# A change to a kernel

A Trainium2 kernel in raw Bass for eight cores. Each change is traced through the code before it is run; then its result is given, and at the end why.

## The inputs

From the reference program:

~~~python
D_MODEL = 1024
BATCH = 8
SEQ = 2048
DEPTH = 1
DEC_BATCH = 128
DEC_SEQ = 1
PAST_LEN = 16384
PAGE_SIZE = 128
POOL_WINDOWS = (2, 4, 8, 16)
N_POOL_GROUPS = len(POOL_WINDOWS)
POOL_WIDTH = D_MODEL // 2
POOL_GROUP = POOL_WIDTH // N_POOL_GROUPS
POOL_STATE = max(POOL_WINDOWS) - 1
GMLP_WIDTH = D_MODEL // 2
N_GMLP_GROUPS = 4
GMLP_GROUP = GMLP_WIDTH // N_GMLP_GROUPS
CHUNK = 128
D_FF = -(-8 * D_MODEL // (3 * 256)) * 256
IN_WIDTH = POOL_WIDTH + 2 * GMLP_WIDTH + 2 * D_MODEL
EPS = 1e-6
kernel_name = "pool_gmlp_gated_hybrid_step"
def setup_inputs(seed: int = 0) -> dict:
    key = jax.random.key(seed)
    ks = jax.random.split(key, 20)
    f32 = jnp.float32
    def nrm(k, shape, scale):
        return jax.random.normal(k, shape, f32) * scale
    def gain(k, shape):
        return 1.0 + 0.02 * jax.random.normal(k, shape, f32)
    return {
        "x_prompt": nrm(ks[0], (BATCH, SEQ, D_MODEL), 1.0),
        "x_sample": nrm(ks[1], (DEC_BATCH, DEC_SEQ, D_MODEL), 1.0),
        "state_pool": nrm(ks[2], (DEPTH, DEC_BATCH, POOL_STATE, POOL_WIDTH), 1.0),
        "w_in": nrm(ks[3], (DEPTH, D_MODEL, IN_WIDTH), D_MODEL ** -0.5),
        "g_mix": gain(ks[4], (DEPTH, D_MODEL)),
        "w_pool": nrm(ks[5], (DEPTH, N_POOL_GROUPS, POOL_GROUP, POOL_GROUP), POOL_GROUP ** -0.5),
        "s_pool": gain(ks[6], (DEPTH, POOL_WIDTH)),
        "w_s": nrm(ks[7], (DEPTH, N_GMLP_GROUPS, CHUNK, CHUNK), CHUNK ** -0.5),
        "b_s": gain(ks[8], (DEPTH, N_GMLP_GROUPS, CHUNK)),
        "g_v": gain(ks[9], (DEPTH, GMLP_WIDTH)),
        "w_pool_out": nrm(ks[10], (DEPTH, POOL_WIDTH, D_MODEL), POOL_WIDTH ** -0.5),
        "w_gmlp_out": nrm(ks[11], (DEPTH, GMLP_WIDTH, D_MODEL), GMLP_WIDTH ** -0.5),
        "w_out": nrm(ks[12], (DEPTH, D_MODEL, D_MODEL), D_MODEL ** -0.5),
        "g_ffn": gain(ks[13], (DEPTH, D_MODEL)),
        "w_gate": nrm(ks[14], (DEPTH, D_MODEL, D_FF), D_MODEL ** -0.5),
        "w_up": nrm(ks[15], (DEPTH, D_MODEL, D_FF), D_MODEL ** -0.5),
        "w_down": nrm(ks[16], (DEPTH, D_FF, D_MODEL), D_FF ** -0.5),
        "g_final": gain(ks[17], (D_MODEL,)),
    }
~~~

## The kernel

This version passes the check below. Parts that the changes do not touch are left out, as marked.

~~~python
import numpy as np
from contextlib import ExitStack
import concourse.bass as bass
import concourse.mybir as mybir
from concourse.bass_utils import run_bass_kernel_spmd
F32 = mybir.dt.float32
BF16 = mybir.dt.bfloat16
AF = mybir.ActivationFunctionType
ALU = mybir.AluOpType
D = 1024
DFF = 2816
NF = DFF // 128
SEQ = 2048
NSMP = 16
NCORES = 8
TPS = 1024
NSUP = SEQ // TPS
TW = TPS + NSMP
EPS = 1e-6
NSLOT = 4
SLOT_ELEMS = 4096
NBANK = 8
ENGS = ('sp', 'pool', 'act', 'dve', 'pe')
def _wblocks():
    out = []
    for cb in (2, 0, 1):
        out.append([('w_in', 8, cb * 512, 512)])
    for q in range(4):
        out.append([('w_in', 8, 1536 + q * 256, 256), ('w_in', 8, 2560 + q * 256, 256)])
        out.append([('w_po', 4, q * 256, 256), ('w_go', 4, q * 256, 256)])
    for half in range(2):
        out.append([('w_out', 8, half * 512, 512)])
    for j in range(NF // 2):
        out.append([('w_gate', 8, j * 256, 256), ('w_up', 8, j * 256, 256)])
    for (f0, nf) in ((0, 6), (6, 8), (14, 8)):
        for half in range(2):
            out.append([('w_down%d' % f0, nf, half * 512, 512)])
    return out
WBLOCKS = _wblocks()
WPIECE = [4096 if i < 2 else 1024 for i in range(len(WBLOCKS))]
WTOT = 128 * sum(k * m for blk in WBLOCKS for (_, k, _, m) in blk)
class Prog:
    def __init__(self):
        self.streams = {e: [] for e in ENGS}
        self.seq = {e: 0 for e in ENGS}
        self.waited = {e: {} for e in ENGS}
        self.lw = {}
        self.rd = {}
        self.dcnt = {}
    def _deps(self, eng, reads, writes):
        deps = []
        for r in reads:
            t = self.lw.get(r)
            if t is not None:
                deps.append(t)
        for w in writes:
            t = self.lw.get(w)
            if t is not None:
                deps.append(t)
            deps.extend(self.rd.get(w, ()))
        need = {}
        for (sk, val, peng) in deps:
            if peng == 'pe' and eng == 'pe':
                continue
            if self.waited[eng].get(sk, 0) >= val:
                continue
            if need.get(sk, 0) < val:
                need[sk] = val
        for sk, val in need.items():
            self.waited[eng][sk] = val
        return list(need.items())
    def _commit(self, tok, reads, writes):
        for r in reads:
            self.rd.setdefault(r, []).append(tok)
        for w in writes:
            self.lw[w] = tok
            self.rd[w] = []
    def op(self, eng, fn, reads=(), writes=()):
        waits = self._deps(eng, reads, writes)
        self.seq[eng] += 1
        sk = 'E_' + eng
        tok = (sk, self.seq[eng], eng)
        self._commit(tok, reads, writes)
        self.streams[eng].append((waits, fn, sk, 1))
        return tok
    def dma(self, q, fn, sk, reads=(), writes=()):
        waits = self._deps(q, reads, writes)
        self.dcnt[sk] = self.dcnt.get(sk, 0) + 16
        tok = (sk, self.dcnt[sk], None)
        self._commit(tok, reads, writes)
        self.streams[q].append((waits, fn, sk, 16))
        return tok
    def wait_all(self, eng, sks):
        waits = [(sk, self.dcnt[sk]) for sk in sks if self.dcnt.get(sk, 0) > 0]
        self.streams[eng].append((waits, None, None, 0))
    def sem_keys(self):
        keys = ['E_' + e for e in ('pool', 'act', 'dve', 'pe')]
        keys += sorted(self.dcnt.keys())
        return keys
    def run(self, eng, e, sems):
        for (waits, fn, sk, inc) in self.streams[eng]:
            for (wk, val) in waits:
                e.wait_ge(sems[wk], val)
            if fn is None:
                continue
            ins = fn(e)
            ins.then_inc(sems[sk], inc)
def build_nc():
    nc = bass.Bass("TRN2", target_bir_lowering=False)
    def din(name, shape):
        return nc.dram_tensor(name, list(shape), F32, kind="ExternalInput").ap()
    def dout(name, shape):
        return nc.dram_tensor(name, list(shape), F32, kind="ExternalOutput").ap()
    xp = din("xp", [SEQ, D])
    xs = din("xs", [NSMP, D])
    st = din("st", [NSMP * 15, 512])
    wpk = din("wpk", [1, WTOT])
    rows = din("rows", [1, 2048])
    w_pool = din("w_pool", [4, 128, 128])
# ... lines 120 to 135 left out
    with es:
        def sb(name, shape, dt):
            return es.enter_context(nc.sbuf_tensor(name, list(shape), dt))
        def ps(name, shape, dt):
            return es.enter_context(nc.psum_tensor(name, list(shape), dt))
        xbuf = sb("xbuf", [128, 9, D], F32)
        hT = sb("hT", [128, 8, TW], BF16)
        ovl = sb("ovl", [128, 25408], BF16)
        AB = sb("AB", [128, 2, 16 + TPS], F32)
# ... lines 145 to 150 left out
        AB_RES = [('ab', a_, k_) for a_ in range(2) for k_ in ('h', 0, 1, 2)]
        SHR_RES = ['t1', 't2'] + [('gab', a_, b_) for a_ in range(2) for b_ in range(2)]
        xstage_res = [AB_RES, AB_RES, SHR_RES, SHR_RES]
        ring = sb("ring", [128, NSLOT, SLOT_ELEMS], BF16)
        gmix_rep = sb("gmix_rep", [128, D], F32)
        gffn_rep = sb("gffn_rep", [128, D], F32)
# ... lines 157 to 175 left out
        NCOL = 96
# ... lines 177 to 198 left out
        actT = ovl[:, 0:NF * TW].rearrange("p (f t) -> p f t", f=NF)
        PS = [ps("ps%d" % i, [128, 512], F32) for i in range(NBANK)]
        PSB = [p[:, :].bitcast(BF16).rearrange("p (k t) -> p k t", k=8) for p in PS]
        P = Prog()
        state = {'bank': 0, 'col': 0, 'hb': 0, 'yo': 0, 'ft': 0, 'ga': 0, 'cp': 0, 'jk': 0, 'yb': 0}
        held = set()
        def bank():
            while True:
                b = state['bank']
                state['bank'] = (b + 1) % NBANK
                if b not in held:
                    return b
        def newcol():
            c = state['col']
            state['col'] += 1
            assert c < NCOL
            return c
        def nxt(key, n):
            v = state[key]
            state[key] = (v + 1) % n
            return v
        def slot_view(slot, off, k, m):
            return ring[:, slot, off:off + k * m].rearrange("p (k m) -> p k m", k=k)
        offs = []
        o_ = 0
        for blk in WBLOCKS:
            e_ = sum(k * m for (_, k, _, m) in blk)
            offs.append((o_, e_))
            o_ += 128 * e_
        blocks = offs * NSUP
        carry = {}
        rstate = {'issued': 0, 'next': 0}
        def ring_issue(j, after=()):
            slot = j % NSLOT
            off, ne = blocks[j]
            pc = WPIECE[j % len(WBLOCKS)]
            dst = ring[:, slot, 0:ne].rearrange("p (c e) -> p c e", e=pc)
            src = wpk[0:1, off:off + 128 * ne].rearrange("o (c p e) -> p (o c) e", p=128, e=pc)
            P.dma('pool',
                  (lambda e, dst=dst, src=src: e.dma_start(out=dst, in_=src)),
                  'w%d' % slot, reads=list(after), writes=[('ring', slot, 0), ('ring', slot, 1)])
            rstate['issued'] = j + 1
        def ring_next():
            j = rstate['next']
            rstate['next'] += 1
            assert j < rstate['issued']
            slot = j % NSLOT
            return j, slot, [('ring', slot, 0), ('ring', slot, 1)]
        def ring_release(j):
            if j + NSLOT < len(blocks):
                assert rstate['issued'] == j + NSLOT
                ring_issue(j + NSLOT)
        cres = []
        def cdma(q, dst, src, res, noncontig=False, own=None):
            def fn(e, dst=dst, src=src):
                if noncontig:
                    with nc.allow_non_contiguous_dma(reason="tiny constant"):
                        return e.dma_start(out=dst, in_=src)
                return e.dma_start(out=dst, in_=src)
            if own is not None:
                P.dma(q, fn, own, reads=(), writes=[res])
                return
            sk = {'sp': 'cst', 'act': 'csta', 'pool': 'cstp'}[q]
            P.dma(q, fn, sk, reads=(), writes=[res])
            cres.append((sk, res))
        def xload(sidx, slot, after=()):
            R = 128 if slot < 8 else NSMP
            src = xp[sidx * TPS + slot * 128:sidx * TPS + (slot + 1) * 128, :] if slot < 8 else xs[:, :]
            P.dma('sp', (lambda e: e.dma_start(out=xbuf[:R, slot, :], in_=src)),
                  'x%d' % slot, reads=list(after), writes=[('x', slot, 0), ('x', slot, 1)])
        cdma('act', ybuf[0:1, 0:2, :], rows.rearrange("o (a c) -> o a c", a=2), ('ybuf', 0), own='c_rows')
        P.lw[('ybuf', 1)] = P.lw[('ybuf', 0)]
        xload(0, 0)
        xload(0, 8)
        xload(0, 1)
        for slot in range(2, 8):
            xload(0, slot)
        cdma('pool', ident_b[:, :], c_ident[:, :], 'ident_b', own='c_idb')
        ring_issue(0, after=[('x', 1, 0)])
        def late_pool_consts():
            ring_issue(1)
            cdma('pool', ws_nat[:, :, :], w_s.rearrange("g i j -> i g j"), 'ws_nat', own='c_wsnat')
            cdma('pool', wpool_b[:, :, :], w_pool.rearrange("g c d -> c g d"), 'wpool', own='c_wpool')
            cdma('pool', bs_row[:, :], b_s[0:1, :], 'bs_row', own='c_bsrow')
        def late_sp_consts():
            cdma('sp', gffn_rep[:, :], g_ffn[0:1, :].partition_broadcast(128), 'gffn', own='c_gffn')
            cdma('sp', gfin_rep[:, :], g_fin[0:1, :].partition_broadcast(128), 'gfin', own='c_gfin')
            P.dma('sp', lambda e: e.dma_start(out=nps[:, 0:14, :], in_=st3[:, 1:15, :]), 'omisc')
        def mid_sp_consts():
            def cd(dst, src, res):
                P.dma('sp', lambda e: e.dma_start(out=dst, in_=src), 'c_' + res, reads=[('ring', 1, 0)], writes=[res])
            cd(invcnt[:, :, :], c_invcnt.rearrange("p (g t) -> p g t", g=4), 'invcnt')
            cd(mask_f[:, :], c_mask[:, :], 'mask_f')
            cd(stb[:, 0, :], st[0:120, :], 'stb')
            cd(stb[:, 1, :], st[120:240, :], 'stb1')
            cd(sel[:, :, :, :], c_sel.rearrange("p (h g t) -> p h g t", h=2, g=4), 'sel')
            cd(spT[:, :], s_pool[:, :], 'spT')
            cd(ident_f[:, :], c_ident[:, :], 'ident_f')
        P.op('dve', lambda e: e.memset(mhalf[:, :], -0.5), writes=['mhalf'])
        P.op('dve', lambda e: e.memset(ones_f[:, :], 1.0), writes=['ones_f'])
        P.op('dve', lambda e: e.memset(ones_b[:, :], 1.0), writes=['ones_b'])
        P.op('act', lambda e: e.activation(out=tmp16[:, 0:1], in_=mhalf[:, 0:1], func=AF.Gelu_apprx_tanh),
             reads=['mhalf'], writes=['tmp16'])
        P.op('dve', lambda e: e.memset(ss[:, :], 0.0), writes=[('ss', c) for c in range(NCOL)])
        def mm_group(out, lhs_fn, rhs_fn, n):
            def fn(e):
                ins = None
                for i in range(n):
                    ins = e.matmul(out=out, lhsT=lhs_fn(i), rhs=rhs_fn(i), start=(i == 0), stop=(i == n - 1))
                return ins
            return fn
        def mm_quads(b, lhs_fn, rhs_fn, n):
            def fn(e):
                ins = None
                for i in range(n):
                    j = i % 4
                    ins = e.matmul(out=PS[b][32 * j:32 * j + NSMP, :], lhsT=lhs_fn(i), rhs=rhs_fn(i),
                                   start=(i < 4), stop=(i >= n - 4), tile_position=(0, 32 * j))
                return ins
            return fn
        def add_quads(b, dst, dst_res, first):
            for j in range(4):
                src = PS[b][32 * j:32 * j + NSMP, :]
                if j == 0 and first:
                    P.op('dve', lambda e, src=src: e.tensor_copy(out=dst, in_=src), writes=[dst_res, ('ps', b)])
                else:
                    P.op('dve', lambda e, src=src: e.tensor_tensor(out=dst, in0=dst, in1=src, op=ALU.add),
                         reads=[dst_res], writes=[dst_res, ('ps', b)])
        def rstd_stages(src_ap, R, width, src_res, ms_eng='dve'):
            k = newcol()
            def st_sq():
                ji = nxt('jk', 2)
                P.op('act', lambda e: e.activation(out=junk[:R, ji, 0:width], in_=src_ap, func=AF.Square,
                                                   accum_out=ss[:R, k:k + 1]),
                     reads=list(src_res), writes=[('ss', k), ('junk', ji)])
            def st_rs():
                P.op(ms_eng, lambda e: e.tensor_scalar(out=ms[:R, k:k + 1], in0=ss[:R, k:k + 1],
                                                      scalar1=1.0 / width, scalar2=EPS,
                                                      op0=ALU.mult, op1=ALU.add),
                     reads=[('ss', k)], writes=[('ms', k)])
                P.op('pool', lambda e: e.tensor_tensor(out=rs[:R, k:k + 1], in0=ms[:R, k:k + 1],
                                                       in1=mhalf[:R, 0:1], op=ALU.pow),
                     reads=[('ms', k), 'mhalf'], writes=[('rs', k)])
            return k, st_sq, st_rs
        def rstd_chain(src_ap, R, width, src_res):
            k, a, b = rstd_stages(src_ap, R, width, src_res)
            a()
            b()
            return k
        def norm_stages(slot, R, col0, grep, gres, by_dma=False, src=None, src_res=None, copy_eng='act'):
            xres = [('x', slot, 0), ('x', slot, 1)] if src_res is None else list(src_res)
            xsrc = xbuf[:R, slot, :] if src is None else src
            k, st_sq, st_rs = rstd_stages(xsrc, R, D, xres, ms_eng=('pool' if copy_eng == 'dve' else 'dve'))
            box = {}
            def st_h():
                hi = nxt('hb', 3)
                box['hi'] = hi
                P.op('dve', lambda e: e.scalar_tensor_tensor(out=hb[:R, hi, :], in0=xsrc,
                                                             scalar=rs[:R, k:k + 1], in1=grep[:R, :],
                                                             op0=ALU.mult, op1=ALU.mult),
                     reads=xres + [('rs', k), gres] + (['gmix2'] if gres == 'gmix' else []), writes=[('hb', hi)])
            def st_tr():
                hi = box['hi']
                dst = hT[:, :, col0:col0 + R]
                if by_dma:
                    P.dma('sp', (lambda e: e.dma_start_transpose(out=dst, in_=hb[:R, hi, :])), 'tr%d' % hi,
                          reads=[('hb', hi)], writes=[('hT', slot, 0), ('hT', slot, 1)])
                    return
                b = bank()
                def trf(e):
                    ins = None
                    for kc in range(8):
                        ins = e.transpose(out=PSB[b][:, kc, :R], in_=hb[:R, hi, kc * 128:(kc + 1) * 128],
                                          identity=ident_b[:R, :R])
                    return ins
                P.op('pe', trf, reads=[('hb', hi), 'ident_b'], writes=[('ps', b)])
                src = PSB[b][:, :, :R]
                def st_cp():
                    if copy_eng == 'dve':
                        P.op('dve', lambda e: e.tensor_copy(out=dst, in_=src),
                             writes=[('hT', slot, 0), ('hT', slot, 1), ('ps', b)])
                    else:
                        P.op('act', lambda e: e.activation(out=dst, in_=src, func=AF.Copy),
                             writes=[('hT', slot, 0), ('hT', slot, 1), ('ps', b)])
                if copy_eng == 'dve':
                    held.add(b)
                    box['cp'] = lambda: (held.discard(b), st_cp())
                else:
                    st_cp()
            def st_copy():
                box['cp']()
# ... lines 390 to 392 left out
        def pipeline(steps, lags):
            n = len(steps)
            for i in range(n + max(lags)):
                for si in range(len(lags)):
                    t = i - lags[si]
                    if 0 <= t < n:
                        steps[t][si]()
        def hT_res(tl):
            r = []
            for t in tl:
                r += [('hT', t, 0), ('hT', t, 1)]
            return r
        def ws_prep():
            wb_ = bank()
            def ws_tr(e):
                ins = None
                for g in range(4):
                    ins = e.transpose(out=PSB[wb_][:, g, :], in_=ws_nat[:, g, :], identity=ident_b[:, :])
                return ins
            P.op('pe', ws_tr, reads=['ws_nat', 'ident_b'], writes=[('ps', wb_)])
            for g in range(4):
                P.op('dve', lambda e, g=g: e.tensor_tensor(out=wsT[:, g, :], in0=PSB[wb_][:, g, :], in1=mask_f[:, :],
                                                           op=ALU.mult),
                     reads=['mask_f'], writes=[('wsT', g), ('ps', wb_)])
        row_later = []
        def row_bcast(lo, n, dst, res, eng):
            b = bank()
            src = ybuf[0:1, lo // 1024, lo % 1024:lo % 1024 + n]
            P.op('pe', mm_group(PS[b][:, 0:n], lambda i: ones_f[0:1, :], lambda i: src, 1),
                 reads=[('ybuf', lo // 1024), 'ones_f'], writes=[('ps', b)])
            def cp():
                held.discard(b)
                P.op('dve', lambda e: e.tensor_copy(out=dst, in_=PS[b][:, 0:n]), writes=[res, ('ps', b)])
            if eng == 'later':
                held.add(b)
                row_later.append(cp)
            else:
# ... lines 430 to 434 left out
        def warm(n):
            b = bank()
            P.op('pe', mm_group(PS[b][:, 0:128], lambda i: ident_b[:, :], lambda i: ident_b[:, :], n),
                 reads=['ident_b'], writes=[('ps', b)])
        for s in range(NSUP):
# ... lines 440 to 446 left out
            t0 = s * TPS
            cj, cslot, cres_ = ring_next()
            wv = slot_view(cslot, 0, 8, 512)
            def c_tile(slot, R, col0, wv=wv, cres_=cres_, after_mm=None, split=False):
                b = bank()
                P.op('pe', mm_group(PS[b][:R, :],
                                    lambda i, col0=col0, R=R: hT[:, i, col0:col0 + R],
                                    lambda i, wv=wv: wv[:, i, :], 8),
                     reads=cres_ + hT_res([slot]), writes=[('ps', b)])
                src, src_w = PS[b][:R, :], [('ps', b)]
                if after_mm is not None:
                    held.add(b)
                    after_mm()
                    held.discard(b)
                fi = nxt('ft', 2)
                k, v_sq, v_rs = rstd_stages(ftmp[:R, fi, :], R, 512, [('ftmp', fi)], ms_eng=('pool' if s == 0 else 'dve'))
                def v_gelu():
                    P.op('act', lambda e: e.activation(out=ftmp[:R, fi, :], in_=src, func=AF.Gelu_apprx_tanh),
                         reads=[], writes=[('ftmp', fi)] + src_w)
                    v_sq()
                def v_out():
                    if slot < 8:
                        P.op('dve', lambda e: e.scalar_tensor_tensor(
                            out=vtok[:R, slot, :], in0=ftmp[:R, fi, :], scalar=rs[:R, k:k + 1], in1=gv_rep[:R, :],
                            op0=ALU.mult, op1=ALU.mult),
                             reads=[('ftmp', fi), ('rs', k), 'gv'], writes=[('vtok', slot)])
                    else:
                        P.op('dve', lambda e: e.scalar_tensor_tensor(
                            out=vout[:R, :], in0=ftmp[:R, fi, :], scalar=rs[:R, k:k + 1], in1=gv_rep[:R, :],
                            op0=ALU.mult, op1=ALU.mult),
                             reads=[('ftmp', fi), ('rs', k), 'gv'], writes=['vout'])
                        P.op('dve', lambda e: e.tensor_copy(out=vtok[:R, slot, :], in_=vout[:R, :]),
                             reads=['vout'], writes=[('vtok', slot)])
                        P.dma('sp', lambda e: e.dma_start(out=nvs[:, :], in_=vout[:NSMP, :]), 'omisc', reads=['vout'])
                if split:
                    return v_gelu, v_rs, v_out
                v_gelu()
                v_rs()
                v_out()
            if s == 0:
                hts = tts[:2] + tts[8:] + tts[2:8]
                hst = [norm_stages(slot, R, col0, gmix_rep, 'gmix', copy_eng='dve') for (slot, R, col0) in hts]
                n_ = len(hts)
                kv = [newcol() for _ in range(n_)]
                def at(t_, fn_):
                    if 0 <= t_ < n_:
                        fn_(t_)
                def v_dst(t_):
                    slot, R, col0 = hts[t_]
                    return vg[:, slot, :] if slot < 8 else ftmp[:R, 0, :]
                vbank = {}
                def v_mm(t_):
                    slot, R, col0 = hts[t_]
                    b = bank()
                    vbank[t_] = b
                    P.op('pe', mm_group(PS[b][:R, :], lambda i: hT[:, i, col0:col0 + R], lambda i, wv=wv: wv[:, i, :], 8),
                         reads=cres_ + hT_res([slot]), writes=[('ps', b)])
                def v_gelu(t_):
                    slot, R, col0 = hts[t_]
                    b = vbank[t_]
                    vd = v_dst(t_)
                    k = kv[t_]
                    P.op('act', lambda e: e.activation(out=vd, in_=PS[b][:R, :], func=AF.Gelu_apprx_tanh),
                         writes=[('vg', slot), ('ps', b)] + ([('ftmp', 0)] if slot == 8 else []))
                    ji = nxt('jk', 2)
                    P.op('act', lambda e: e.activation(out=junk[:R, ji, 0:512], in_=vd, func=AF.Square,
                                                       accum_out=ss[:R, k:k + 1]),
                         reads=[('vg', slot)], writes=[('ss', k), ('junk', ji)])
                def v_rs(lo, hi):
                    ka, kb = kv[lo], kv[hi - 1] + 1
                    P.op('pool', lambda e: e.tensor_scalar(out=ms[:, ka:kb], in0=ss[:, ka:kb], scalar1=1.0 / 512,
                                                           scalar2=EPS, op0=ALU.mult, op1=ALU.add),
                         reads=[('ss', k_) for k_ in range(ka, kb)], writes=[('ms', k_) for k_ in range(ka, kb)])
                    P.op('pool', lambda e: e.tensor_tensor(out=rs[:, ka:kb], in0=ms[:, ka:kb],
                                                           in1=mhalf[:, 0:1].to_broadcast([128, kb - ka]), op=ALU.pow),
                         reads=[('ms', k_) for k_ in range(ka, kb)] + ['mhalf'],
                         writes=[('rs', k_) for k_ in range(ka, kb)])
                def v_out(t_):
                    slot, R, col0 = hts[t_]
                    vd = v_dst(t_)
                    k = kv[t_]
                    dst, dres = (vtok[:, slot, :], ('vtok', slot)) if slot < 8 else (vout[:, :], 'vout')
                    P.op('dve', lambda e: e.scalar_tensor_tensor(
                        out=dst, in0=vd, scalar=rs[:R, k:k + 1], in1=gv_rep[:R, :], op0=ALU.mult, op1=ALU.mult),
                         reads=[('vg', slot), ('rs', k), 'gv'], writes=[dres] + ([('ftmp', 0)] if slot == 8 else []))
                    if slot == 8:
                        P.op('dve', lambda e: e.tensor_copy(out=vtok[:R, 8, :], in_=vout[:, :]),
                             reads=['vout'], writes=[('vtok', 8)])
                        P.dma('sp', lambda e: e.dma_start(out=nvs[:, :], in_=vout[:, :]), 'omisc', reads=['vout'])
                warm(10)
                for i_ in range(n_ + 6):
                    at(i_ - 3, v_mm)
                    at(i_ - 1, lambda t_: hst[t_][2]())
                    at(i_ - 1, lambda t_: hst[t_][3]())
                    if i_ == 1:
                        warm(12)
                    if i_ == 3:
                        while row_later:
                            row_later.pop(0)()
                    at(i_ - 2, lambda t_: hst[t_][4]())
                    at(i_, lambda t_: hst[t_][0]())
                    at(i_, lambda t_: hst[t_][1]())
                    at(i_ - 6, v_gelu)
                    if i_ == 7:
                        late_pool_consts()
                        mid_sp_consts()
                    if i_ in (9, 12, 14):
                        lo_ = {9: 0, 12: 3, 14: 6}[i_]
                        v_rs(lo_, lo_ + 3)
                        for t_ in range(lo_, lo_ + 3):
                            v_out(t_)
                ring_issue(2)
            else:
                nsd = carry['nsd45']
                for c_ in range(8):
                    c_tile(*tts[c_], after_mm=(nsd[7][3] if c_ == 2 else None))
            if s == 0:
                ring_issue(3)
            ring_release(cj)
            bj, bslot, bres = ring_next()
            wv = slot_view(bslot, 0, 8, 512)
            b4_list = []
            deferred_ops = []
            npp_pending = []
            mid_ops = []
            for g in range(4):
                w = 2 ** (g + 1)
                ai = g % 2
                abres = [('ab', ai, k_) for k_ in ('h', 0, 1, 2)]
                if s == 0:
                    P.op('dve', lambda e, ai=ai: e.memset(AB[:, ai, 0:16], 0.0), writes=[('ab', ai, 'h')])
                else:
                    P.op('dve', lambda e, ai=ai, g=g: e.tensor_copy(out=AB[:, ai, 0:16], in_=halo[:, g, :]),
                         reads=[('halo', g)], writes=[('ab', ai, 'h')])
                for ci, (c0, W, tl) in enumerate(nts):
                    b = bank()
                    P.op('pe', mm_group(PS[b][:, :W],
                                        lambda i, g=g, wv=wv: wv[:, i, g * 128:(g + 1) * 128],
                                        lambda i, c0=c0, W=W: hT[:, i, c0:c0 + W], 8),
                         reads=bres + hT_res(tl), writes=[('ps', b)])
                    Wp = min(W, TPS - c0)
                    P.op('act', lambda e, b=b, ai=ai, c0=c0, W=Wp: e.activation(
                        out=AB[:, ai, 16 + c0:16 + c0 + W], in_=PS[b][:, :W], func=AF.Copy),
                         reads=[], writes=[('ab', ai, ci), ('ps', b)])
                    if Wp < W:
                        P.op('act', lambda e, b=b, g=g, Wp=Wp, W=W: e.activation(
                            out=aTs[:, g, :], in_=PS[b][:, Wp:W], func=AF.Copy),
                             reads=[], writes=[('aTs', g), ('ps', b)])
                while npp_pending:
                    npp_pending.pop(0)()
                if s == 0 and g == 0:
                    ws_prep()
                def pool_chain(g=g, w=w, ai=ai, abres=abres, defer=False):
                    def OP(*a_, **k_):
                        if defer:
                            deferred_ops.append(lambda: P.op(*a_, **k_))
                        else:
                            P.op(*a_, **k_)
                    L = TPS
                    A = AB[:, ai, :]
                    OP('dve', lambda e, A=A: e.tensor_tensor(out=t1[:, 1:16 + L], in0=A[:, 1:16 + L],
                                                               in1=A[:, 0:15 + L], op=ALU.add),
                         reads=abres, writes=['t1'])
                    if g >= 1:
                        OP('dve', lambda e: e.tensor_tensor(out=t2[:, 3:16 + L], in0=t1[:, 3:16 + L],
                                                              in1=t1[:, 1:14 + L], op=ALU.add),
                             reads=['t1'], writes=['t2'])
                    if g >= 2:
                        OP('dve', lambda e: e.tensor_tensor(out=t1[:, 7:16 + L], in0=t2[:, 7:16 + L],
                                                              in1=t2[:, 3:12 + L], op=ALU.add),
                             reads=['t2'], writes=['t1'])
                    if g >= 3:
                        OP('dve', lambda e: e.tensor_tensor(out=t2[:, 15:16 + L], in0=t1[:, 15:16 + L],
                                                              in1=t1[:, 7:8 + L], op=ALU.add),
                             reads=['t1'], writes=['t2'])
                    wsum = t1 if g in (0, 2) else t2
# ... lines 623 to 637 left out
                    else:
                        def npp_ops(A=A, g=g, abres=abres):
                            b = bank()
                            P.op('pe', lambda e: e.transpose(out=PS[b][:15, 0:128], in_=A[:, L + 1:L + 16],
                                                             identity=ident_f[:, :]),
                                 reads=[abres[2], 'ident_f'], writes=[('ps', b)])
                            P.op('act', lambda e: e.activation(out=nppbuf[:15, g * 128:(g + 1) * 128],
                                                               in_=PS[b][:15, 0:128], func=AF.Copy),
                                 reads=[], writes=[('nppbuf', g), 'vout', ('ps', b)])
# ... lines 647 to 650 left out
                    if s == 0:
                        def smp_ops(g=g, w=w):
                            b = bank()
                            P.op('pe', mm_group(PS[b][:, 0:NSMP],
                                                lambda i: stb[:, i, g * 128:(g + 1) * 128],
                                                lambda i: sel[:, i, g, :], 2),
                                 reads=['stb', 'stb1', 'sel'], writes=[('ps', b)])
                            P.op('dve', lambda e: e.scalar_tensor_tensor(
                                out=pooled[:, g, TPS:TW], in0=aTs[:, g, :], scalar=(1.0 / w - 1.0),
                                in1=PS[b][:, 0:NSMP], op0=ALU.mult, op1=ALU.add),
                                 reads=[('aTs', g)], writes=[('pooled', g, 's'), ('ps', b)])
                        if defer:
# ... lines 663 to 668 left out
                def b4(g=g):
                    for (c0, W, tl) in nts:
                        b = bank()
                        pres = [('pooled', g)] + ([('pooled', g, 's')] if c0 + W > TPS else [])
                        P.op('pe', lambda e, b=b, g=g, c0=c0, W=W: e.matmul(
                            out=PS[b][:, :W], lhsT=wpool_b[:, g, :], rhs=pooled[:, g, c0:c0 + W],
                            start=True, stop=True),
                             reads=pres + ['wpool'], writes=[('ps', b)])
                        P.op('act', lambda e, b=b, g=g, c0=c0, W=W: e.activation(
                            out=paT[:, g, c0:c0 + W], in_=PS[b][:, :W], func=AF.Copy, scale=spT[:, g:g + 1]),
                             reads=['spT'], writes=[('paT', g, c0), ('ps', b)])
# ... lines 680 to 683 left out
            if s == 0:
                def atr_ops():
                    b = bank()
                    def atr(e):
                        ins = None
                        for g in range(4):
                            ins = e.transpose(out=PS[b][:NSMP, g * 128:(g + 1) * 128], in_=aTs[:, g, :],
                                              identity=ident_f[:, :])
                        return ins
                    P.op('pe', atr, reads=[('aTs', g) for g in range(4)] + ['ident_f'], writes=[('ps', b)])
                    P.op('act', lambda e: e.activation(out=npsbuf[:NSMP, :], in_=PS[b][:NSMP, :], func=AF.Copy),
                         reads=[], writes=['npsbuf', ('ps', b)])
                    P.dma('sp', lambda e: e.dma_start(out=nps[:, 14, :], in_=npsbuf[:NSMP, :]), 'omisc',
                          reads=['npsbuf'])
                mid_ops.append(atr_ops)
            dj, dslot, dres = ring_next()
            wv = slot_view(dslot, 0, 8, 512)
            for g in range(4):
                for (c0, W, tl) in nts:
                    bU = bank()
                    P.op('pe', mm_group(PS[bU][:, :W],
                                        lambda i, g=g, wv=wv: wv[:, i, g * 128:(g + 1) * 128],
                                        lambda i, c0=c0, W=W: hT[:, i, c0:c0 + W], 8),
                         reads=dres + hT_res(tl), writes=[('ps', bU)])
                    fi = nxt('ft', 2)
                    P.op('act', lambda e, bU=bU, fi=fi, W=W: e.activation(out=ftmp[:, fi, :W], in_=PS[bU][:, :W],
                                                                         func=AF.Gelu_apprx_tanh),
                         reads=[], writes=[('ftmp', fi), ('ps', bU)])
                    ptl = [t_ for t_ in tl if t_ < 8]
                    n_pt = len(ptl)
                    Wp = n_pt * 128
                    bS = bank()
                    def spat(e, bS=bS, g=g, ptl=ptl, n_pt=n_pt, Wp=Wp):
                        ins = e.matmul(out=PS[bS][:, :Wp].rearrange("p (j i) -> p j i", j=n_pt), lhsT=ones_b[0:1, :],
                                       rhs=bs_row[0:1, g * 128:(g + 1) * 128].rearrange("o (j i) -> o j i", j=1)
                                       .to_broadcast([1, n_pt, 128]), start=True, stop=False)
                        for j, tslot in enumerate(ptl):
                            ins = e.matmul(out=PS[bS][:, j * 128:(j + 1) * 128],
                                           lhsT=vtok[:, tslot, g * 128:(g + 1) * 128], rhs=wsT[:, g, :],
                                           start=False, stop=(j == n_pt - 1))
                        return ins
                    P.op('pe', spat, reads=[('vtok', t) for t in ptl] + [('wsT', g), 'bs_row', 'ones_b'],
                         writes=[('ps', bS)])
                    P.op('dve', lambda e, bS=bS, fi=fi, g=g, c0=c0, Wp=Wp: e.tensor_tensor(
                        out=sgT[:, g, c0:c0 + Wp], in0=ftmp[:, fi, :Wp], in1=PS[bS][:, :Wp], op=ALU.mult),
                         reads=[('ftmp', fi)], writes=[('sgT', g, c0), ('ps', bS)])
                    if Wp < W:
                        bS = bank()
                        P.op('pe', lambda e, g=g, bS=bS: e.transpose(out=PSB[bS][:, 0, :NSMP],
                                                                     in_=vtok[:NSMP, 8, g * 128:(g + 1) * 128],
                                                                     identity=ident_b[:NSMP, :NSMP]),
                             reads=[('vtok', 8), 'ident_b'], writes=[('ps', bS)])
                        P.op('dve', lambda e, g=g, bS=bS: e.tensor_scalar(
                            out=stmp[:, :], in0=PSB[bS][:, 0, :NSMP], scalar1=w00rep[:, g:g + 1],
                            scalar2=b0rep[:, g:g + 1], op0=ALU.mult, op1=ALU.add),
                             reads=['w00'], writes=['stmp', ('ps', bS)])
                        P.op('dve', lambda e, fi=fi, g=g, Wp=Wp, W=W: e.tensor_tensor(
# ... lines 741 to 803 left out
            def h_mm(gw, uw, hres, fl, c0, W, tl):
                bG = bank(); bU = bank()
                P.op('pe', mm_group(PS[bG][:, :W],
                                    lambda i: gw[:, i, fl * 128:(fl + 1) * 128],
                                    lambda i: hT[:, i, c0:c0 + W], 8),
                     reads=hres + hT_res(tl), writes=[('ps', bG)])
                P.op('pe', mm_group(PS[bU][:, :W],
                                    lambda i: uw[:, i, fl * 128:(fl + 1) * 128],
                                    lambda i: hT[:, i, c0:c0 + W], 8),
                     reads=hres + hT_res(tl), writes=[('ps', bU)])
                return bG, bU
            def h_evac(f, c0, W, bG, bU):
                fi = nxt('ft', 2)
                P.op('act', lambda e: e.activation(out=ftmp[:, fi, :W], in_=PS[bG][:, :W], func=AF.Silu),
                     reads=[], writes=[('ftmp', fi), ('ps', bG)])
                P.op('dve', lambda e: e.tensor_tensor(
                    out=actT[:, f, c0:c0 + W], in0=ftmp[:, fi, :W], in1=PS[bU][:, :W], op=ALU.mult),
                     reads=[('ftmp', fi)], writes=[('actT', f, c0), ('ps', bU)])
# ... lines 822 to 830 left out
            for (slot, R, col0) in (tts[:4] + tts[8:] + tts[4:8]):
                def st_mm(slot=slot, R=R, col0=col0):
                    c0n = chunk_of[slot]
                    for half in range(2):
# ... lines 835 to 850 left out
                def st0(st_mm=st_mm, sq=ns[0]):
                    st_mm()
                    sq()
# ... lines 854 to 861 left out
            def h_do(jj, fl, ni):
                hj_, gw, uw, hres = hblk[jj]
                c0, W, tl = nts[ni]
                return (2 * jj + fl, c0, W) + h_mm(gw, uw, hres, fl, c0, W, tl)
# ... lines 866 to 886 left out
            for bk, (f0, nf) in enumerate(fgroups[:2]):
                for half in range(2):
# ... lines 889 to 897 left out
                    for (slot, R, col0) in (tts[:4] + tts[8:] + tts[4:8]):
                        def st_mm(slot=slot, R=R, col0=col0, wv=wv, ires=ires, half=half, f0=f0, nf=nf):
                            c0n = chunk_of[slot]
                            b = bank()
# ... lines 902 to 936 left out
            for (slot, R, col0) in (tts[4:8] + tts[:4] + tts[8:]):
                def mm_half(half, slot=slot, R=R, col0=col0, f0=f0, nf=nf, wvs_=wvs_, iress=iress):
                    c0n = chunk_of[slot]
                    b = bank()
# ... lines 941 to 952 left out
                def sq_half(half, slot=slot, R=R, ks=ks):
                    ji = nxt('jk', 2)
                    k_ = ks[half]
                    P.op('act', lambda e: e.activation(out=junk[:R, ji, 0:512],
                                                       in_=xbuf[:R, slot, half * 512:(half + 1) * 512],
                                                       func=AF.Square, scale=1.0 / 32, accum_out=ss[:R, k_:k_ + 1]),
                         reads=[('x', slot, half)], writes=[('ss', k_), ('junk', ji)])
                def st_rs(R=R, ks=ks):
                    ka, kb = ks
                    P.op('dve', lambda e: e.tensor_scalar(out=ms[:R, ka:ka + 1], in0=ss[:R, ka:ka + 1],
                                                          scalar1=ss[:R, kb:kb + 1], scalar2=EPS,
                                                          op0=ALU.add, op1=ALU.add),
                         reads=[('ss', ka), ('ss', kb)], writes=[('ms', ka)])
                    P.op('pool', lambda e: e.tensor_tensor(out=rs[:R, ka:ka + 1], in0=ms[:R, ka:ka + 1],
                                                           in1=mhalf[:R, 0:1], op=ALU.pow),
                         reads=[('ms', ka), 'mhalf'], writes=[('rs', ka)])
                def y_buf(own, R=R):
                    yi = nxt('yo', 3) if own else nxt('yb', 5)
                    if yi < 3:
                        return yi, ybuf[:R, yi, :], [('ybuf', yi)]
                    if yi == 3:
                        return yi, shr[:R, 0:D], ['t1', ('gab', 0, 0), ('gab', 0, 1), ('xstage', 2)]
                    return yi, shr[:R, 1056:1056 + D], ['t2', ('gab', 1, 0), ('gab', 1, 1), ('xstage', 3)]
                def y_part(yb, lo, hi, slot=slot, R=R, ks=ks):
                    yi, ysl, yres = yb
                    P.op('dve', lambda e: e.scalar_tensor_tensor(
                        out=ysl[:, lo:hi], in0=xbuf[:R, slot, lo:hi], scalar=rs[:R, ks[0]:ks[0] + 1],
                        in1=gfin_rep[:R, lo:hi], op0=ALU.mult, op1=ALU.mult),
                         reads=[('x', slot, 0), ('x', slot, 1), ('rs', ks[0]), 'gfin'],
                         writes=yres + [('yhalf', yi)] if lo == 0 else [('yhalf', yi)])
                def y_store(yb, lo, hi, q='sp', slot=slot, t0=t0):
                    yi, ysl, yres = yb
                    dst = yp[t0 + slot * 128:t0 + (slot + 1) * 128, lo:hi] if slot < 8 else ys[:, lo:hi]
                    P.dma(q, (lambda e: e.dma_start(out=dst, in_=ysl[:, lo:hi])),
                          'o%d' % yi if q == 'sp' else 'oz',
                          reads=(yres if lo == 0 else []) + ([('yhalf', yi)] if hi == D else []))
                def y_all(own, slot=slot, y_buf=y_buf, y_part=y_part, y_store=y_store, s=s):
                    yb = y_buf(own)
                    y_part(yb, 0, D)
                    y_store(yb, 0, D)
                    if s + 1 < NSUP and slot < 8:
                        xload(s + 1, slot)
# ... lines 995 to 1056 left out
        for key in P.sem_keys():
            sems[key] = es.enter_context(nc.semaphore(key))
        with nc.Block() as block:
            @block.sync
            def _(e):
                P.run('sp', e, sems)
            @block.gpsimd
            def _(e):
                P.run('pool', e, sems)
            @block.scalar
            def _(e):
                P.run('act', e, sems)
            @block.vector
            def _(e):
                P.run('dve', e, sems)
            @block.tensor
            def _(e):
                P.run('pe', e, sems)
# ... lines 1075 to 1090 left out
_NC_CACHE = {}
# ... lines 1092 to 1134 left out
~~~

## The check

Each version is built for the chip and then run in the instruction-level simulator with its race detector on. The run must end, and the outputs must be finite and agree with the reference within bounds. A version can fail by a data race, a semaphore race, a deadlock, NaN or inf, wrong values, a read of memory that it has not written, or a refusal by the build. The simulator fills memory that was never written with NaN and refuses most reads of bytes that still belong to an earlier tile.

## Change 1, to the kernel above

~~~diff
--- before.py
+++ after.py
@@ -37,7 +37,7 @@
             out.append([('w_down%d' % f0, nf, half * 512, 512)])
     return out
 WBLOCKS = _wblocks()
-WPIECE = [4096 if i < 2 else 1024 for i in range(len(WBLOCKS))]
+WPIECE = [2048 if i < 1 else 4096 if i < 2 else 1024 for i in range(len(WBLOCKS))]
 WTOT = 128 * sum(k * m for blk in WBLOCKS for (_, k, _, m) in blk)
 class Prog:
     def __init__(self):
@@ -238,6 +238,16 @@
                   (lambda e, dst=dst, src=src: e.dma_start(out=dst, in_=src)),
                   'w%d' % slot, reads=list(after), writes=[('ring', slot, 0), ('ring', slot, 1)])
             rstate['issued'] = j + 1
+        def ring_issue_halves(j, after=()):
+            slot = j % NSLOT
+            off, ne = blocks[j]
+            for h_ in range(2):
+                dst = ring[:, slot, h_ * (ne // 2):(h_ + 1) * (ne // 2)]
+                src = wpk[0:1, off + h_ * 64 * ne:off + (h_ + 1) * 64 * ne].rearrange("o (p e) -> (o p) e", p=128)
+                P.dma('pool',
+                      (lambda e, dst=dst, src=src: e.dma_start(out=dst, in_=src)),
+                      'wh%d' % h_, reads=list(after), writes=[('ring', slot, h_)])
+            rstate['issued'] = j + 1
         def ring_next():
             j = rstate['next']
             rstate['next'] += 1
@@ -274,7 +284,7 @@
         for slot in range(2, 8):
             xload(0, slot)
         cdma('pool', ident_b[:, :], c_ident[:, :], 'ident_b', own='c_idb')
-        ring_issue(0, after=[('x', 1, 0)])
+        ring_issue_halves(0, after=[('x', 0, 0)])
         def late_pool_consts():
             ring_issue(1)
             cdma('pool', ws_nat[:, :, :], w_s.rearrange("g i j -> i g j"), 'ws_nat', own='c_wsnat')
@@ -495,19 +505,43 @@
                     slot, R, col0 = hts[t_]
                     return vg[:, slot, :] if slot < 8 else ftmp[:R, 0, :]
                 vbank = {}
+                def v_part(t_, h_):
+                    slot, R, col0 = hts[t_]
+                    if h_ == 0:
+                        vbank[t_] = bank()
+                        held.add(vbank[t_])
+                    b = vbank[t_]
+                    def fn(e):
+                        ins = None
+                        for i in range(4 * h_, 4 * h_ + 4):
+                            ins = e.matmul(out=PS[b][:R, :], lhsT=hT[:, i, col0:col0 + R], rhs=wv[:, i, :],
+                                           start=(i == 0), stop=(i == 7))
+                        return ins
+                    P.op('pe', fn, reads=[cres_[h_]] + hT_res([slot]), writes=[('ps', b)])
                 def v_mm(t_):
-                    slot, R, col0 = hts[t_]
-                    b = bank()
-                    vbank[t_] = b
-                    P.op('pe', mm_group(PS[b][:R, :], lambda i: hT[:, i, col0:col0 + R], lambda i, wv=wv: wv[:, i, :], 8),
-                         reads=cres_ + hT_res([slot]), writes=[('ps', b)])
+                    if t_ == 0:
+                        v_part(0, 0)
+                    elif t_ == 1:
+                        v_part(1, 0)
+                        v_part(0, 1)
+                    elif t_ == 2:
+                        v_part(1, 1)
+                        v_part(2, 0)
+                        v_part(2, 1)
+                    else:
+                        v_part(t_, 0)
+                        v_part(t_, 1)
                 def v_gelu(t_):
                     slot, R, col0 = hts[t_]
                     b = vbank[t_]
                     vd = v_dst(t_)
-                    k = kv[t_]
                     P.op('act', lambda e: e.activation(out=vd, in_=PS[b][:R, :], func=AF.Gelu_apprx_tanh),
                          writes=[('vg', slot), ('ps', b)] + ([('ftmp', 0)] if slot == 8 else []))
+                    held.discard(b)
+                def v_sq(t_):
+                    slot, R, col0 = hts[t_]
+                    vd = v_dst(t_)
+                    k = kv[t_]
                     ji = nxt('jk', 2)
                     P.op('act', lambda e: e.activation(out=junk[:R, ji, 0:512], in_=vd, func=AF.Square,
                                                        accum_out=ss[:R, k:k + 1]),
@@ -533,9 +567,11 @@
                         P.op('dve', lambda e: e.tensor_copy(out=vtok[:R, 8, :], in_=vout[:, :]),
                              reads=['vout'], writes=[('vtok', 8)])
                         P.dma('sp', lambda e: e.dma_start(out=nvs[:, :], in_=vout[:, :]), 'omisc', reads=['vout'])
+                vsq_at = {9: (0, 1), 10: (2, 3), 11: (4, 5), 12: (6,), 13: (7,), 14: (8,)}
+                vrs_at = {11: 0, 12: 3, 14: 6}
                 warm(10)
                 for i_ in range(n_ + 6):
-                    at(i_ - 3, v_mm)
+                    at(i_ - 4, v_mm)
                     at(i_ - 1, lambda t_: hst[t_][2]())
                     at(i_ - 1, lambda t_: hst[t_][3]())
                     if i_ == 1:
@@ -546,16 +582,19 @@
                     at(i_ - 2, lambda t_: hst[t_][4]())
                     at(i_, lambda t_: hst[t_][0]())
                     at(i_, lambda t_: hst[t_][1]())
-                    at(i_ - 6, v_gelu)
+                    at(i_ - 5, v_gelu)
+                    for t_ in vsq_at.get(i_, ()):
+                        v_sq(t_)
                     if i_ == 7:
                         late_pool_consts()
                         mid_sp_consts()
-                    if i_ in (9, 12, 14):
-                        lo_ = {9: 0, 12: 3, 14: 6}[i_]
+                    if i_ == 9:
+                        ring_issue(2)
+                    if i_ in vrs_at:
+                        lo_ = vrs_at[i_]
                         v_rs(lo_, lo_ + 3)
                         for t_ in range(lo_, lo_ + 3):
                             v_out(t_)
-                ring_issue(2)
             else:
                 nsd = carry['nsd45']
                 for c_ in range(8):
~~~

### Trace

1. Hunks in order.
 - `WPIECE[0]` goes from 4096 to 2048, which is the piece size of weight block 0 in `wpk` and in `ring`.
 - `ring_issue_halves` is new. It makes two pool DMAs into `ring[:, 0, 0:2048]` and `[2048:4096]`, with semaphores `wh0` and `wh1`.
 - The issue of block 0 uses it and waits on `('x', 0, 0)` instead of `('x', 1, 0)`.
 - `v_mm` becomes `v_part` halves on held PSUM banks, interleaved for tiles 0 and 1.
 - `v_gelu` loses its square, which becomes `v_sq` and runs later.
 - The schedule moves `v_mm` to lag 4, `v_gelu` to lag 5, `v_rs` to trips 11, 12 and 14, and `ring_issue(2)` to trip 9.

2. Do the halves address the right bytes? `ne` is 8*512 = 4096. Half h starts at `off + h_*64*4096` and holds 128 rows of 2048. That is piece c = h of `(c p e)` with e = 2048. On the second pass, `ring_issue(30)` uses `pc = 2048` and `dst` as `p (c e)`, the same layout. The host packing is left out; it has to use `WPIECE`. Chunk i of `wv` starts at i*512, so chunks 0 to 3 are half 0 and 4 to 7 half 1, matching `reads=[cres_[h_]]`. This closes.

3. Do the semaphores hold? `wh0` and `wh1` each get one DMA and reach 16. The Trainium skill's DMA page says only the full 16 means all the data landed, and each semaphore has one DMA in flight. `sem_keys` collects both from `dcnt`. The later load of slot 0, `ring_issue(4)`, writes both `('ring', 0, h)` and so waits on both halves and on PE's readers. The pool queue's wait on x0 depends only on an SP load.

4. Does `ring_release` still assert correctly? `issued` is 1, then 2 at trip 7, 3 at trip 9, and 4 at `ring_issue(3)`. `ring_release(0)` needs 4. It closes.

5. Can the lags use something not yet recorded?
 - Tile t is copied to `hT` at trip t+2; its first `v_part` is at t+4.
 - Tile 0 gets half 0 at trip 4 and half 1 at trip 5, inside `v_mm(1)`, before `v_gelu(0)` of that trip.
 - Tile 1 ends in trip 6 before `v_gelu(1)`. Tile 8 has `v_mm` at 12 and `v_gelu` at 13.
 - `v_sq` for 8 is at 14, ahead of `v_rs(6, 9)` in the same trip. At 11, tiles 0 to 2 have squares from 9 and 10; at 12, tiles 3 to 5 from 10 and 11.
 The order holds.

6. Can interleaved groups spoil accumulation, or banks run out? Tiles 0 and 1 are open together, but in different held banks, and `start` clears only its own bank (the Trainium skill's PSUM page: the zero region is one bank). At trip 5 at most two v banks and two transpose banks are held, of eight. `row_later` has been emptied at trip 3. It closes.

7. What does each new closure capture? `P.op` only stores the function: `self.streams[eng].append((waits, fn, sk, 1))`. `ins = fn(e)` runs in `P.run`, inside the final `nc.Block()`, after the whole Python loop over `s`. In `v_part`, `h_`, `b`, `R` and `col0` are locals of that call, so they stay. But `rhs=wv[:, i, :]` sits in `def fn(e)` with no `wv` default, and `v_part` has no such parameter. `wv` is thus the variable of `build_nc`. The removed line had `lambda i, wv=wv: wv[:, i, :]`, which froze it while `v_mm` ran.

8. Is `wv` rebound before `P.run`? Yes: `wv = slot_view(bslot, 0, 8, 512)` and `wv = slot_view(dslot, 0, 8, 512)` come later in the same pass, and again for s = 1. If the D block of s = 1 were last, it would be j = 30+2 = 32, slot 32 % 4 = 0, offset 0, 8 by 512. That view equals block 0's, and the fault would be invisible. So the last assignment must be found.

9. In the down phase, `def st_mm(... wv=wv, ires=ires, half=half, f0=f0, nf=nf)` takes a view for each `bk` and `half`; its assignment is in the left-out lines, but the view must be that of its own weight block. `_wblocks` has 3+8+2+11+6 = 30 blocks, with the down blocks at 24 to 29. `fgroups[:2]` covers 24 to 27, so in pass s = 1 the last is 30+27 = 57, slot 1, of shape 8 by 512. If the left-out final group also assigns `wv`, its blocks are 58 and 59, slots 2 and 3. None of these is slot 0. The shape with nf = 8 accepts i up to 7, so the build is not refused by an index.

10. What do those bytes hold when `v_part(0, 0)` executes? It waits on `('ring', 0, 0)`, the half-0 DMA, and on `hT`. Slot 1 is first written by `ring_issue(1)` in `late_pool_consts()` at trip 7. That DMA sits on the pool queue behind the pow for tile 7. That pow needs ACT's square of tile 7, which follows `v_gelu(1)` on ACT, and `v_gelu(1)` needs the matmuls of tiles 0 and 1. So for those tiles slot 1 is certainly unwritten. Slots 2 and 3 are issued later still, at trip 9 and after the loop. The matmul multiplies by never-written SBUF, which the simulator fills with NaN.

11. Is there a race as well? From tile 2 on, PE reads slot 1 while the `w1` DMA may be writing it, and nothing orders the pair, because PE's declared read is slot 0. That unordered access comes after tile 0's matmul. Had all been loaded, the weights would be the wrong block.

12. Weighing: the DMA halves, semaphores, banks and schedule close. The late-bound `wv` does not. The first fault met is tile 0's matmul taking unwritten ring bytes, so NaN enters PSUM and then `vg`, `vtok` and the outputs. The race over slot 1 follows, and the reading of it as a never-written access is a near relative. The residual doubt is the left-out last assignment of `wv`. The forecast is a failure by NaN.

Verdict before the run: it produces NaN or inf (chance of passing: 6 in 100).

### Result

The version read memory that it had not written, or went out of bounds.

~~~text
RuntimeError: Attempt to read data for sbuf tensor ring (id: 12) accessed memory that's uninitialized
~~~

## Trying a fix

Steps 7 to 10 found this fault. The message names `ring`, read uninitialized: `rhs=wv[:, i, :]` in `v_part` runs with the last `wv`, likely a view of slot 1, 2 or 3. A repair can freeze the view while `v_part` records; a default on `fn` does that.

~~~diff
--- before.py
+++ after.py
@@ -512,5 +512,5 @@
                         held.add(vbank[t_])
                     b = vbank[t_]
-                    def fn(e):
+                    def fn(e, wv=wv):
                         ins = None
                         for i in range(4 * h_, 4 * h_ + 4):
~~~

`v_part` is called in the trip loop, before `wv = slot_view(bslot, 0, 8, 512)`, so the default holds the view of slot 0. Each half then reads the bytes its declared wait covers, in both halves of every tile. What the first fault may have hidden is the left-out host packing, which must follow `WPIECE`, and the order of the held banks. The trace closes the printed parts, so a pass is likely. Chance of passing: 90 in 100.

The patched version passed the check.

The only line that differs is the default on `fn`; the version was not run on a chip. The patch cures the fault, adds no wait and gives up nothing of the change. No other printed place needs mending. The tries' reading of the last `wv` as slot 1, 2 or 3 rests on left-out lines, as "likely" says. The split DMAs, lags and held banks passed together, none alone.

## Why change 1 failed

The rule is Python's late binding, and it comes from the code: a free name in a stored function is looked up when `P.run` calls it, while a default is evaluated when the function is defined. Before the change, `lambda i, wv=wv` did this while `v_mm` ran. The declared reads in `cres_[h_]` were fixed at recording, so they did not follow the rebound view. A chip would be harmed too: by the code, it would multiply by bytes that are not block 0's weights.

The trace in hindsight. The trace found the right cause, but its forecast form was not met: the simulator refused the read, and no NaN was reported. Steps 7 and 10 decided it.

False: step 12, "The first fault met is tile 0's matmul taking unwritten ring bytes, so NaN enters PSUM"; the message is an error at the read of `ring`, ahead of any such value. The last sentence of step 10, that the matmul multiplies by those bytes, is false of the run for the same reason. The other numbers recount: 30 blocks, j = 32 in slot 0, j = 57 in slot 1, 58 and 59 in slots 2 and 3.

Step 9 rested on left-out lines for the last `wv`. The result settles that it was not block 0's view, but not which slot it was. Step 11's race, which takes that slot to be slot 1, was not reached by the run. The patched version lacks it, since its reads match the declared slot.

To carry over. When a function is stored and run later, check each of its free names for a rebinding before that run, and compare the bytes it then reads with the declared dependency. Where a read meets never-written memory, the simulator may refuse the read itself, as here, before any NaN reaches an output.
